# A change to a kernel

A Trainium2 kernel in raw Bass. Each change is traced through the code before it is run; then its result is given, and at the end why.

## The inputs

From the reference program:

~~~python
D_MODEL = 1024
BATCH = 1
SEQ = 256
DEPTH = 2
CHUNK = 64
Q_BLOCK = 128
P_DIM = 256
MLA_HEADS = 8
MLA_NOPE = 64
MLA_ROPE = 32
MLA_V = 64
Q_LORA = 256
KV_LORA = 256
ROPE_BASE = 10000.0
SB_HEADS = 8
SB_DIM = 64
FOX_HEADS = 16
FOX_DIM = 64
D_FF = ((-(-8 * D_MODEL // 3)) + 255) // 256 * 256
DEEPNORM_ALPHA = (2.0 * DEPTH) ** 0.25
DEEPNORM_BETA = (8.0 * DEPTH) ** -0.25
N_EVEN = (DEPTH + 1) // 2
N_ODD = DEPTH // 2
IN_A = Q_LORA + KV_LORA + MLA_ROPE
IN_B = 3 * SB_HEADS * SB_DIM
IN_C = 3 * FOX_HEADS * FOX_DIM + FOX_HEADS
MIX_A = MLA_HEADS * MLA_V + SB_HEADS * SB_DIM
MIX_C = FOX_HEADS * FOX_DIM
DEPTH_2 = 1
D_MIX = D_MODEL
RET_HEADS = 4
RET_DK = 128
RET_DV = 128
RET_CHUNK = 128
NSA_HEADS = 8
NSA_KV_GROUPS = 2
NSA_HPG = NSA_HEADS // NSA_KV_GROUPS
NSA_DH = 64
CMP_LEN = 32
CMP_STRIDE = 16
CMP_HID = 256
SEL_BLOCK = 64
SEL_TOPN = 16
WINDOW = 512
FORCED_SCORE = 1e9
ROPE_THETA = 10000.0
PEER_HEADS = 8
PEER_NKEYS = 128
PEER_TOPK = 16
PEER_DQ = 256
def setup_inputs(seed=0):
    out = dict(first_inputs(seed))
    for name, value in second_inputs(seed + 1).items():
        if name != "x":
            out[name + "_2"] = value
    return out
def setup_inputs(seed=0):
    import zlib
    import numpy as np
    out = dict(_drawn_inputs(seed))
    spreads = {}
    factors = {'a_q_norm': 8.0,
     'a_kv_norm': 8.0,
     'ple_b_gate': 8.0,
     'b_ada_2': 3.448,
     'g_norm_mix_2': 8.0,
     'pe_cmp_k_2': 8.0,
     'pe_cmp_v_2': 8.0,
     'w_cmp_k1_2': 3.569,
     'b_cmp_k1_2': 8.0,
     'w_cmp_k2_2': 3.546,
     'b_cmp_v1_2': 40.966,
     'g_norm_ffn_2': 7.647,
     'g_norm_final_2': 7.789}
    for name, (base, spread) in spreads.items():
        noise = np.random.default_rng([zlib.crc32(name.encode()), seed]).standard_normal(out[name].shape)
        drawn = base * np.exp(spread * noise) if base else spread * noise
        out[name] = __import__('jax').numpy.asarray(drawn.astype(out[name].dtype))
    for name, factor in factors.items():
        out[name] = (out[name] * factor).astype(out[name].dtype)
    return out
~~~

## The kernel

This version passes the check below. Parts that the changes do not touch are left out, as marked.

~~~python
from contextlib import ExitStack
import numpy as np
import concourse.bass as bass
from concourse import mybir
F32 = mybir.dt.float32
F32R = mybir.dt.float32r
U32 = mybir.dt.uint32
ALU = mybir.AluOpType
ACT = mybir.ActivationFunctionType
AX = mybir.AxisListType
ENG = mybir.EngineType
P = 128
S = 256
NT = S // P
D = 1024
KD = D // P
HALF = 512
# ... lines 18 to 20 left out
NH = 8
DH = 64
FOXH = 16
CHUNK = 64
NOPE, ROPE = 64, 32
QKD = NOPE + ROPE
# ... lines 27 to 32 left out
FIRST = 36
TB = 4
# ... lines 35 to 42 left out
KEEP = {}
EARLY = {}
VEC = {}
def _columns(table, spec):
    at = 0
# ... lines 48 to 63 left out
        self.e, self.sem, self.n, self.seen = engine, nc.alloc_semaphore(f"{name}_done"), 0, {}
    def did(self, instruction):
        instruction.then_inc(self.sem, 1)
        self.n += 1
        return (self.sem, self.n)
    def wait(self, *results):
        for r in results:
            if r is None:
                continue
            sem, value = r
            if self.seen.get(id(sem), 0) < value:
                self.e.wait_ge(sem, value)
                self.seen[id(sem)] = value
def build(nc, a, out):
# ... lines 78 to 80 left out
    T, C, V, G = pe.e, act.e, dve.e, pool.e
# ... lines 82 to 88 left out
    def sb(stack, name, shape, dt=F32):
        return stack.enter_context(nc.sbuf_tensor(name, shape, dt))
    def load(engine, dst, src, name):
        sem = nc.alloc_semaphore(f"ld_{name}")
        engine.dma_start(dst, src).then_inc(sem, 16)
        return (sem, 16)
    banks = base.enter_context(nc.psum_tensor("bank", [P, 8 * HALF], F32))
    bank = [banks[:, i * HALF:(i + 1) * HALF] for i in range(8)]
# ... lines 97 to 107 left out
    ident = keep[:, slice(*KEEP["ident"])]
# ... lines 109 to 168 left out
        T.matmul(o, left[0], right[0], start=start, stop=False, skip_group_check=True)
        T.matmul(o, left[0], right[1], start=False, stop=False, skip_group_check=True)
        return T.matmul(o, left[1], right[0], start=False, stop=stop, skip_group_check=True)
    operand = {"ready": []}
    def need_x(k):
        if operand["ready"]:
            pe.wait(operand["ready"][k // 2])
    first_token = {}
    def two_k(dst, j, nk, left, need, hold=False, by_token=False, meantime=None):
        def products(h, l):
            ks = (2 * j, 2 * j + 1)
            for k in ks:
                need(k)
            for a_, b_ in ((0, 0), (0, 1), (1, 0), (1, 1)):
                t, kk = (a_, b_) if by_token else (b_, a_)
                k, ts, cs = ks[kk], slice(t * P, (t + 1) * P), slice(kk * HALF, (kk + 1) * HALF)
# ... lines 185 to 191 left out
    def project(left, nk, dst, width=HALF, need=no_need, hold=False, by_token=False):
# ... lines 193 to 197 left out
        def products(h, l):
            for k in range(nk):
                for t in range(NT):
                    ts = slice(t * P, (t + 1) * P)
# ... lines 202 to 205 left out
    def feature_piece(dst, low=V):
# ... lines 207 to 246 left out
    def split_banks(banks, turned, gain, bias, tmp, lows):
        operand["ready"] = []
        highs = []
        for j in range(len(banks) + 1):
            if j < len(banks):
# ... lines 252 to 255 left out
                g = act.did(C.activation(tmp[:, k + 1, :], banks[j][:, S:2 * S], ACT.Identity, bias=bias(k + 1),
                                         scale=gain(k + 1)))
# ... lines 258 to 264 left out
                operand["ready"].append(dve.did(V.tensor_tensor(xl[:, 2 * i:2 * i + 2, :], src, xh[:, 2 * i:2 * i + 2, :],
                                                                ALU.subtract)))
# ... lines 267 to 285 left out
    def token_scale(st, t, stats_done):
# ... lines 287 to 290 left out
        G.wait_ge(*e)
        return pool.did(G.tensor_tensor(ln_rstd[:, t:t + 1], ln_var[:, t:t + 1], nhalf[:, 0:1], ALU.pow))
    def layer_norm(z, st, first, y, src, turn_banks, g, b, lows, meanwhile=None):
# ... lines 294 to 321 left out
        rms["first"] = dve.did(V.tensor_scalar(sv0[:, :], src, 1.0 / D, 1e-6, ALU.mult, ALU.add))
        rms["powers"] = {}
    def rms_token(ss, n, t, squared):
        V.wait_ge(*rms["first"])
# ... lines 326 to 328 left out
        G.wait_ge(*e)
        rms["powers"][t] = pool.did(G.tensor_tensor(rms["rr"][:, t:t + 1], rms["sv"][:, t:t + 1], nhalf[:, 0:1], ALU.pow))
    def x_block(t, g, r):
        gs = slice(g * HALF, (g + 1) * HALF)
# ... lines 333 to 335 left out
    def rope(dst, src, cos, sin, h, d, scope_tiles, ready, free=None):
# ... lines 337 to 343 left out
        dve.wait(*ready, free)
# ... lines 345 to 348 left out
        return pool.did(G.tensor_tensor(dst, tav, tbv, ALU.add)), m
    def values(o_banks, col, dv, w, v):
        T.matmul(o_banks[0][:, col:col + dv], w[:, 0:P], v[0], start=True, stop=True, skip_group_check=True)
        T.matmul(o_banks[1][:, col:col + dv], w[:, P:2 * P], v[0], start=True, stop=False, skip_group_check=True)
# ... lines 353 to 359 stand in the diff
    def new_operand():
        operand["ready"] = [None] * (KD // 2)
    def deliver(j, b, done):
# ... lines 363 to 366 left out
        operand["ready"][j] = dve.did(V.tensor_tensor(xl[:, 2 * j:2 * j + 2, :], src, xh[:, 2 * j:2 * j + 2, :],
                                                      ALU.subtract))
    def softmax_stream(units, mask, scale, scores, turns, outs, taken, give, masked, fill, opened=None, closing=None):
        n = name("ss")
        scope = ExitStack()
        sc = [sb(scope, f"{n}_s{i}", [P, 384]) for i in range(2)]
        pr = [sb(scope, f"{n}_p{i}", [P, 384]) for i in range(3)]
        pt = [sb(scope, f"{n}_t{i}", [P, 384]) for i in range(2)]
        nm = sb(scope, f"{n}_m", [P, len(units), NT])
        sums = sb(scope, f"{n}_sum", [P, len(units), NT])
        rec = sb(scope, f"{n}_rec", [P, len(units), NT])
        expd, normed, turned, moved, valued = {}, {}, {}, {}, {}
        for st in range(len(units) + 3):
            u = st
            if u < len(units):
                _, q, k, v, gate, _, _, ready = units[u]
                b = scores[u % 2]
                pe.wait(masked.get(u - 2), *ready())
                T.matmul(b[:, 0:P], q[:, 0:P], k[:, 0:P], start=True, stop=True, skip_group_check=True)
                scored = pe.did(T.matmul(b[:, P:3 * P], q[:, P:2 * P], k, start=True, stop=True,
                                         skip_group_check=True))
# ... lines 388 to 399 left out
            if 0 <= u < len(units):
# ... lines 401 to 410 left out
                normed[u] = [
                    dve.did(V.tensor_scalar(pr[u % 3][:, 0:P], pr[u % 3][:, 0:P], rec[:, u, 0:1], None, ALU.mult)),
                    pool.did(G.tensor_scalar(pr[u % 3][:, P:384], pr[u % 3][:, P:384], rec[:, u, 1:2], None, ALU.mult))]
            u = st - 2
            if 0 <= u < len(units):
                b = turns[u % 2]
                pe.wait(*normed[u], moved.get(u - 2))
                for c in range(3):
                    last = T.transpose(b[:, c * P:(c + 1) * P], pr[u % 3][:, c * P:(c + 1) * P], ident)
                turned[u] = pe.did(last)
                lane = dve if u % 2 else act
                lane.wait(turned[u], valued.get(u - 2))
                if u % 2:
                    moved[u] = dve.did(V.tensor_copy(pt[u % 2][:, :], b[:, 0:384]))
                else:
                    moved[u] = act.did(C.activation(pt[u % 2][:, :], b[:, 0:384], ACT.Copy))
            u = st - 3
            if 0 <= u < len(units):
                h, _, _, v, _, first, last_of_head, _ = units[u]
                b = outs[h // 4 % len(outs)]
                T.wait_ge(*moved[u])
                if h % 4 == 0 and first:
# ... lines 433 to 439 stand in the diff
        return scope
    def pair_turn(dst, src, ready, banks, scale=1.0, lane=None):
        done = {}
        for j in range(len(src) // 2):
            b = banks[j % len(banks)]
            pe.wait(*ready, done.get(j - len(banks)))
            for kk in range(2):
                for t in range(NT):
                    s = src[2 * j + kk](t)
                    last = T.transpose(b[0:s.shape[1], kk * S + t * P:kk * S + (t + 1) * P], s, ident)
            tr = pe.did(last)
            rows = s.shape[1]
            src_ = b[0:rows, :].rearrange("p (a t) -> p a t", a=2)
            if lane is dve:
                V.wait_ge(*tr)
                done[j] = dve.did(V.tensor_copy(dst[0:rows, 2 * j:2 * j + 2, :], src_))
            else:
                C.wait_ge(*tr)
                done[j] = act.did(C.activation(dst[0:rows, 2 * j:2 * j + 2, :], src_, ACT.Copy, scale=scale))
# ... lines 459 to 461 left out
    def cst(nm_, lo=0, n=None):
        b0, e0 = EARLY[nm_]
        return con[:, b0 + lo:(e0 if n is None else b0 + lo + n)]
# ... lines 465 to 470 left out
    xt_f = sb(layers, "x_feature_major", [P, KD, S])
# ... lines 472 to 493 left out
    for _ in range(11):
        idle = T.matmul(bank[7][:, 0:S], z[:, 0, 0:P], z[:, 0, 0:S], start=True, stop=True, skip_group_check=True)
    idled = pe.did(idle)
    for j in range(KD // 2):
        js = slice(2 * j, 2 * j + 2)
        act.wait(ld_xt[j])
        hi = act.did(C.activation(xh[:, js, :], xt_f[:, js, :], ACT.Copy))
        dve.wait(hi)
        operand["ready"].append(dve.did(V.tensor_tensor(xl[:, js, :], xt_f[:, js, :], xh[:, js, :], ALU.subtract)))
# ... lines 503 to 506 left out
    def load_behind(used, dst, src, nm_):
        G.wait_ge(s_used, used)
        return load(G, dst, src, nm_)
    def load_tables(used, first, after):
        lo, hi = EARLY[first][0], EARLY[after][0] if after else EARLY["_size"]
        return load_behind(used, con[:, lo:hi], a["early"][:, lo:hi], f"tables_{first}")
    ld_rope = load_tables(1, "cos_a", "chunked")
# ... lines 514 to 524 stand in the diff
        wz = [sb(scope, f"sb_w{i}", [P, 384]) for i in range(2)]
        heads_scope, scope = scope, ExitStack()
        ch = sb(scope, "c_h", [P, 4, S], F32R)
        cl = sb(scope, "c_l", [P, 4, S], F32R)
        cn = sb(scope, "c_n", [P, NT, HALF])
# ... lines 530 to 532 left out
        qa = sb(scope, "qa", [P, NT, NH, QKD])
        ka = sb(scope, "ka", [P, NT, NH, QKD])
        cT = qa[:, :, :, :].rearrange("p t h d -> p (t h d)")[:, 0:4 * S].rearrange("p (k t) -> p k t", k=4)
        kr_f = sb(scope, "kr_f", [ROPE, S])
# ... lines 537 to 555 stand in the diff
            C.wait_ge(*absd[h])
            ex[h] = act.did(C.activation(lz[:, h, :], az[h % 2][:, :], ACT.Exp, scale=-1.0))
        y = project((xh, xl), KD, bank[0:2])
        for lane in lanes:
# ... lines 560 to 571 left out
        for t in range(NT):
            normed.append(dve.did(V.tensor_tensor(
# ... lines 574 to 607 left out
        for t in range(NT):
            kc = pool.did(G.tensor_copy(ka[:, t, :, NOPE:QKD], kr_t[:, t:t + 1, :].broadcast_to([P, NH, ROPE])))
        later["c"] = load_behind(8, ada["silu_c"][:, :], a["c"].broadcast_to([P, D]), "c")
        sb_piece("k", 1, 5, moved["q", 0])
# ... lines 612 to 616 left out
        pe.wait(moved["k", 0], kr_read)
        y = project((ch[:, 0:2, :], cl[:, 0:2, :]), 2, [bank[2][:, 0:256], bank[6][:, 0:256]], 256)
        for t, b in ((0, 2), (1, 6)):
            qr, q_read = rope(qa[:, t, :, NOPE:QKD], bank[b][:, 0:256].rearrange("p (h d) -> p h d", h=NH),
                              cst("cos_a", t * ROPE, ROPE), cst("sin_a", t * ROPE, ROPE), NH, ROPE, rt, [y], kc if t == 0 else qr)
        y = project((ch[:, 2:4, :], cl[:, 2:4, :]), 2, bank[3:5])
        C.wait_ge(*y)
        for t in range(NT):
            kn = act.did(C.activation(ka[:, t, :, 0:NOPE], bank[3 + t][:, :].rearrange("p (h d) -> p h d", h=NH), ACT.Copy))
        pe.wait(moved["q", 1], qn)
# ... lines 627 to 633 stand in the diff
        sb_piece("k", 2, 6, q_read)
        sb_first(2, 5, ex[0])
        pe.wait(qr, qn)
        q1 = pair_turn(qT[:, 0:4, :], [lambda t, h=h: qa[:, t, h, :] for h in range(0, 4)], [vn], [bank[7], bank[0]])
        sb_piece("q", 3, 3, kn)
        sb_first(3, 1, ex[1])
        q2 = pair_turn(qT[:, 4:8, :], [lambda t, h=h: qa[:, t, h, :] for h in range(4, 8)], [q1], [bank[7], bank[0]])
        sb_piece("k", 3, 4, kn)
        sb_first(4, 5, ex[2])
        pe.wait(kc, kn)
        k1 = pair_turn(kT[:, 0:4, :], [lambda t, h=h: ka[:, t, h, :] for h in range(0, 4)], [q2], [bank[7], bank[0]])
        sb_first(5, 1, ex[3])
        pe.wait(moved["q", 2], moved["k", 2])
        y = project((xh, xl), KD, [bank[2][:, :], bank[6][:, :]])
        sb_first(6, 5, ex[4])
        sb_first(7, 1, ex[5])
# ... lines 650 to 656 stand in the diff
        release()
        scope.close()
        for lane in (pe, dve):
            lane.wait(later["masks"])
        later["x"] = load_behind(pos["q"], x[:, :, :], a["x_tm"], "x_tm")
        later["rows"] = load_behind(pos["q"], rows[:, :, :], a["rows0"].unsqueeze(0).broadcast_to([P, 5, D]), "rows0")
        later["tables"] = load_tables(pos["q"], "causal", None)
        new_operand()
        mixed, masked, scored, spz, cum, left, weighed, valued = {}, {}, {}, {}, {}, {}, {}, {}
        zb = [bank[5], bank[6]]
        def give(j, b, done):
            deliver(j, b, done)
            return operand["ready"][j]
# ... lines 670 to 675 left out
        def sb_sums(h):
            b = zb[h % 2]
            T.wait_ge(*spz[h])
            T.matmul(b[:, 0:384], cst("suffix"), lz[:, h, :], start=False, stop=False, skip_group_check=True)
            cum[h] = pe.did(T.matmul(b[:, P:S], ones, lz[:, h, S:384], start=False, stop=True, skip_group_check=True))
        def sb_left(h):
# ... lines 682 to 686 left out
            act.wait(valued.get(h - 2))
            weighed[h] = act.did(C.activation(wz[h % 2][:, :], az[h % 2][:, :], ACT.Exp))
        def sb_values(h):
            T.wait_ge(*weighed[h])
# ... lines 691 to 697 stand in the diff
            if st < NH:
                pe.wait(left.get(st - 2))
                scored[st] = sb_scores(st, zb[st % 2], False)
            if 0 <= st - 1 < NH:
                sb_sums(st - 1)
            if 0 <= st - 2 < NH:
                sb_values(st - 2)
            if st < NH:
# ... lines 706 to 714 stand in the diff
        heads_scope.close()
    def mixer_c(st, norm):
# ... lines 717 to 729 stand in the diff
        ml = sb(scope, "fox_mix_l", [P, KD, S], F32R)
        mixed, masked, split_mix, emptied = {}, {}, {}, {}
        QV = 256
        def give(j, b, done):
# ... lines 734 to 738 left out
        def v_piece(c, half, b):
            def products(h, l):
                for kk in range(4):
                    k = 4 * half + kk
                    need_x(k)
                    for t in range(NT):
                        ts = slice(t * P, (t + 1) * P)
                        last = mm3(bank[b][:, t * QV:(t + 1) * QV], (xh[:, k, ts], xl[:, k, ts]),
                                   (h[:, kk * QV:(kk + 1) * QV], l[:, kk * QV:(kk + 1) * QV]), k == 0 and t == 0, k == KD - 1)
                return last
            if half == 0:
                pe.wait(emptied.get(b))
# ... lines 751 to 758 stand in the diff
            y = feature_piece(bank[b][:, 0:S])
            C.wait_ge(*y)
            for odd in range(2):
                emptied[b] = copied[kind, 2 * m + odd] = act.did(
                    C.activation(dst[0:DH, 2 * m + odd, :], bank[b][odd * DH:(odd + 1) * DH, 0:S], ACT.Copy))
        def out_piece(g, j):
            b = bank[6:8] if g == 0 else bank[0:2]
            if j == 0 and g == 0:
                pe.wait(emptied[6], emptied[7])
            if j == 0 and g == 1:
                pe.wait(masked[FOXH - 2], masked[FOXH - 1])
            last = g == 1 and j == KD // 2 - 1
            mixed[g] = two_k(b, j, KD, (mh, ml), lambda k: pe.wait(split_mix[k // 2]), hold=j == KD // 2 - 1, by_token=last)
# ... lines 772 to 774 left out
        zf = dve.did(V.tensor_scalar(fz[:, :], bank[4][0:FOXH, 0:S], vcol("b_f")[0:FOXH, :], None, ALU.add))
# ... lines 776 to 778 left out
        ex = act.did(C.activation(fe[:, :], fa[:, :], ACT.Exp, scale=-1.0))
# ... lines 780 to 789 left out
        G.wait_ge(*cum)
        ld_cum = load(G, kT[DH:DH + 1, :, :], fcum[:, :], "fox_cum")
# ... lines 792 to 794 left out
        def fill(st):
# ... lines 796 to 827 left out
                head_piece("q", 7, 6)
                head_piece("k", 7, 7)
            elif st < 16:
# ... lines 831 to 839 stand in the diff
        for t in range(NT):
            residual_half(z, st, 0, t, mixed[0], bank[6 + t])
        out_piece(1, 3)
# ... lines 843 to 848 left out
    def ffn(st, scope, layer):
# ... lines 850 to 866 left out
        def tile(u, i):
# ... lines 868 to 871 left out
            for piece, g in ((0, ga), (1, gb)):
                if piece == 0:
                    if i is not None or u >= 3:
                        T.wait_ge(s_gate, 3 * n3 + 3 * (u - 3) + 1 if i is not None else 3 * (u - 3) + 1)
# ... lines 876 to 956 left out
    def ple(scope, layer, p_in, product0, ss):
        u = sb(scope, f"ple_u{layer}", [P, NT, D])
        sig, done, ready = {}, {}, []
# ... lines 960 to 1017 left out
        else:
            s_ = square(0, 1)
# ... lines 1020 to 1041 left out
    def load_rows(lo, hi, read):
        G.wait_ge(*read)
        return load(G, rows[:, lo:hi, :], a["rows1"][lo:hi].unsqueeze(0).broadcast_to([P, hi - lo, D]), f"rows1_{lo}")
    ada["next"] = None
    for layer in range(2):
        ada["every"] = 0
        scope = ExitStack()
        st = sb(scope, f"stats_mix{layer}", [P, NT, 2, 6])
        def norm1(first, y, src, layer=layer, st=st):
            dve.wait(later["rows" if layer == 0 else "rows01"])
            if layer == 0:
                dve.wait(idled)
# ... lines 1054 to 1068 left out
        scope = ExitStack()
        st = sb(scope, f"stats{layer}", [P, NT, 2, 6])
        first, y, sums, p_in = ffn(st, scope, layer)
# ... lines 1072 to 1100 left out
    def diagonals(dg, col):
        for k in range(KD):
            d_ = dve.did(V.tensor_scalar(dg[:, k, :], ident, mod[:, col + k:col + k + 1], None, ALU.mult))
        return d_
    def row_of(row, dg, ready):
        T.wait_ge(*ready)
# ... lines 1107 to 1111 left out
        for g in range(2):
            c = act.did(C.activation(row[:, g * HALF:(g + 1) * HALF], bank[6 + g][:, :], ACT.Copy))
        return row, c
    rms_operand(0, x, LAST, z, xt_f)
# ... lines 1116 to 1118 left out
    scope = ExitStack()
    ga1_row = sb(scope, "ga1", [P, D])
    row_diag = sb(scope, "row_diag", [P, KD, P])
    ss2 = sb(scope, "rms_ss2", [P, NT, 4])
    inner = ExitStack()
    QC = 256
    rtab = [sb(inner, f"rope_n{i}", [P, HALF]) for i in range(2)]
    rot = [sb(inner, f"rotated{i}", [P, NT, QC]) for i in range(4)]
    rv = sb(inner, "rv", [P, NT, HALF])
# ... lines 1128 to 1141 stand in the diff
    cmp2 = sb(inner, "cmp2", [P, 2, P + DH])
    ld_cmp2 = load(G, cmp2[:, :, :], a["cmp2"], "cmp2")
    shifted = sb(inner, "shifted", [P, 2, S])
    win = sb(inner, "win", [P, 16, 2, NCB])
    whole = {n: sb(inner, f"win_h_{n}", [P, 16, 2, NCB], F32R) for n in ("vc", "kc")}
    whole_l = {n: sb(inner, f"win_l_{n}", [P, 16, 2, NCB], F32R) for n in ("vc", "kc")}
# ... lines 1148 to 1151 left out
    vblk = sb(inner, "vblk", [P, 2, 4, DH])
# ... lines 1153 to 1160 left out
    rrs = sb(inner, "ret_rstd", [P, NT * RH])
    nh8 = sb(inner, "nh8", [P, NT * RH])
    zrow = sb(inner, "zero_row", [1, P], F32R)
    G.memset(hidv[:, :, :, :, :], 0.0)
# ... lines 1165 to 1170 stand in the diff
        two_banks = isinstance(b, tuple)
        def products(h, l):
            for k in range(k0, k0 + 4):
                need(k)
            for n_ in range(8):
                t, kk = (n_ // 4, n_ % 4) if by_token else (n_ % 2, n_ // 2)
                k, ts, cs = k0 + kk, slice(t * P, (t + 1) * P), slice(kk * QC, (kk + 1) * QC)
                dst = b[t][:, 0:QC] if two_banks else b[:, t * QC:(t + 1) * QC]
                last = mm3(dst, (left[0][:, k, ts], left[1][:, k, ts]), (h[:, cs], l[:, cs]),
                           k == 0 and (t == 0 or two_banks), k == KD - 1)
                if by_token and t == 0 and kk == 3:
                    first_token["done"] = pe.did(last)
            return last
        return step(products, hold=by_token, meantime=meantime)
# ... lines 1185 to 1187 left out
    def by_token(b):
        return b[:, :].rearrange("p (t c) -> p t c", t=NT)
    def rope_quarter(n, b, h, d, kind, y):
        hd = d // 2
        src = by_token(b)[:, :, 0:h * d].rearrange("p t (h d) -> p t h d", h=h)
        ta, tb = [r[:, 0:NT * h * d].rearrange("p (t h d) -> p t h d", t=NT, h=h) for r in rtab]
        cos = cst(f"cos_{kind}").rearrange("p (t d) -> p t d", t=NT).unsqueeze(2)
        sin = cst(f"sin_{kind}").rearrange("p (t d) -> p t d", t=NT).unsqueeze(2)
        V.wait_ge(*y)
        dve.wait(added.get("last"))
# ... lines 1198 to 1201 left out
        G.wait_ge(*read[n])
        return ta, tb
    def rotated_quarter(n, b, h, d, kind, y, r, free=None):
        rope_quarter(n, b, h, d, kind, y)
        pool.wait(free)
        added[n] = added["last"] = pool.did(G.tensor_tensor(rot[r][:, :, :].rearrange("p t c -> p (t c)"), rtab[0][:, :],
                                                            rtab[1][:, :], ALU.add))
    def turn_quarter(n, r, b, dst, free):
        pe.wait(added[n], free)
        for kk in range(2):
            for t in range(NT):
                last = T.transpose(b[:, kk * S + t * P:kk * S + (t + 1) * P], rot[r][:, t, kk * P:(kk + 1) * P], ident)
        tr = pe.did(last)
        C.wait_ge(*tr)
        turned_in[n] = act.did(C.activation(dst, b[:, :].rearrange("p (a t) -> p a t", a=2), ACT.Copy))
    def turn_key(n, b, ready, free):
        pe.wait(ready, free)
        for g in range(2):
            for t in range(NT):
                last = T.transpose(b[:, g * S + t * P:g * S + (t + 1) * P],
                                   kdup[n][:, t, g, :, :].rearrange("p a d -> p (a d)"), ident)
# ... lines 1223 to 1228 stand in the diff
                                          ta[:, t, 2 * i:2 * i + 2, :].unsqueeze(2).broadcast_to([P, 2, 2, DH]),
                                          tb[:, t, 2 * i:2 * i + 2, :].unsqueeze(2).broadcast_to([P, 2, 2, DH]), ALU.add))
        added[n] = added["last"] = k_
    def windows(n, pe_name):
        dve.wait(turned_in[n], (act.sem, act.n))
        V.tensor_copy(shifted[0:DH, :, :], kT[n][0:DH, :, :])
        V.memset(shifted[DH:P, :, S - 1:S], 0.0)
        sh = dve.did(V.tensor_copy(shifted[DH:P, :, 0:S - 1], kT[n][DH:P, :, 1:S]))
# ... lines 1237 to 1246 left out
        added["win", n] = dve.did(V.tensor_tensor(whole_l[n][:, :, :, :], win[:, :, :, :], whole[n][:, :, :, :],
# ... lines 1248 to 1250 left out
    rotated_quarter("nq0", bank[0], 4, DH, "n", y, 0)
    y = both(bank[1])
    ga1, ga1_done = row_of(ga1_row, row_diag, dg1)
    rotated_quarter("nq1", bank[1], 4, DH, "n", y, 1)
    y = both(bank[2])
    pair_ab = rope_quarter("kcs", bank[2], 4, DH, "n", y)
    doubled("kc", *pair_ab, 0)
    doubled("ks", *pair_ab, 1)
    turn_quarter("nq0", 0, bank[0], nqT[:, 0:2, :], read["nq0"])
    y = both(bank[3])
    C.wait_ge(*y)
    for t in range(NT):
# ... lines 1263 to 1275 stand in the diff
    sg_ = act.did(C.activation(gt_f[:, :], bank[5][0:3 * NH, 0:S], ACT.Sigmoid))
    windows("vc", "pe_v")
    turn_key("kc", bank[3], added["kc"], vs_in)
# ... lines 1279 to 1286 stand in the diff
    td = pe.did(last)
    C.wait_ge(*td)
    for t in range(NT):
        gd = act.did(C.activation(gt[:, t, :].rearrange("p (b h) -> p b h", b=3),
# ... lines 1291 to 1293 left out
    split_mix, masked, cmp_in, copied, decayed = {}, {}, {}, {}, {}
# ... lines 1295 to 1301 left out
    def cmp_piece(n, i, b):
        if i == 0:
            pe.wait(added["win", n])
        def products(h, l):
            for kk in range(4):
                k = 4 * i + kk
                cs = slice(kk * CMPH, (kk + 1) * CMPH)
# ... lines 1309 to 1332 left out
    def cmp_values(b):
        pe.wait(cmp_in["hid", "vc"], ld_cmp2)
# ... lines 1335 to 1345 left out
    def cmp_keys(b):
        pe.wait(cmp_in["hid", "kc"], ld_cmp2)
# ... lines 1348 to 1352 left out
        for odd in range(2):
# ... lines 1354 to 1356 left out
    def cmp_scores(b):
        pe.wait(cmp_in["k"])
        for t in range(NT):
            for m in range(NH // 2):
                last = T.matmul(b[:, t * S + m * 2 * NCB:t * S + (m + 1) * 2 * NCB], nqT[:, m, t * P:(t + 1) * P],
                                kc_pair[:, m // 2, :, :].rearrange("p a c -> p (a c)"), start=True, stop=True,
                                skip_group_check=True)
        s_ = pe.did(last)
        V.wait_ge(*s_)
# ... lines 1366 to 1405 left out
    def opened(g):
        pe.wait(zr)
        T.matmul(bank[4][:, :], zrow[:, :], xh[0:1, 0:2, :].rearrange("p a t -> p (a t)"), start=True, stop=False,
                 skip_group_check=True)
# ... lines 1410 to 1415 left out
    def ret_scores(h, b, free):
        pe.wait(turned_in["rq0"], turned_in["rq1"], turned_in["rk0"], turned_in["rk1"] if h >= 2 else None, free)
        T.matmul(b[:, 0:S], rkT[:, h, 0:P], rqT[:, h, :], start=True, stop=True, skip_group_check=True)
        decayed["scores", h] = pe.did(T.matmul(b[:, S:384], rkT[:, h, P:S], rqT[:, h, P:S], start=True, stop=True,
                                               skip_group_check=True))
# ... lines 1421 to 1423 left out
    def ret_values():
        pe.wait(*[decayed[h] for h in range(RH)], copied["rv0"], copied["rv1"])
# ... lines 1426 to 1430 left out
    def ret_stats():
        V.wait_ge(*copied["values"])
        for t in range(NT):
            for h in range(RH):
                c0 = t * QC + h % 2 * P
# ... lines 1436 to 1442 left out
        G.wait_ge(*e)
        copied["rstd"] = pool.did(G.tensor_tensor(rrs[:, :], rvr[:, :], nh8[:, :], ALU.pow))
    def ret_norm():
        V.wait_ge(*copied["rstd"])
        for h in range(RH):
            for t in range(NT):
                c0 = t * QC + h % 2 * P
# ... lines 1450 to 1452 left out
    def ret_gate(c):
        gs = slice(c * QC, (c + 1) * QC)
        V.wait_ge(*copied[f"rg{c}"])
        V.wait_ge(*copied["norm", c])
        copied["gated", c] = dve.did(V.tensor_tensor(rmix[:, :, gs], rmix[:, :, gs], rg[:, :, gs], ALU.mult))
    def ret_turn(c):
        b = bank[5 + c]
        T.wait_ge(*copied["gated", c])
# ... lines 1461 to 1467 left out
        copied[n] = act.did(C.activation(dst[:, :, c * QC:(c + 1) * QC], by_token(b), kind))
    product = {}
    outs_of = [bank[7], bank[5], bank[6], (bank[0], bank[1])]
    def out_piece(g, half, free=None, by_token=False, meantime=None):
        pe.wait(free)
        return quarter(outs_of[g], (mh, ml), 4 * half, lambda k: pe.wait(split_mix[k // 2]), by_token, meantime)
    def fill(st):
# ... lines 1475 to 1487 left out
        elif st == 3:
            cmp_row("vc", bank[5])
            pe.wait(turned_in["rq0"])
# ... lines 1491 to 1497 left out
        elif st == 5:
            cmp_row("kc", bank[6])
            pe.wait(turned_in["rq1"])
# ... lines 1501 to 1511 left out
        elif st == 8:
            rotated_quarter("rk1", bank[5], 2, RDK, "r", product["rk1"], 1, turned_in["nq1"])
            cmp_weights()
            pe.wait(turned_in["rk0"])
            product["rv0"] = both(bank[7])
        elif st == 9:
# ... lines 1518 to 1520 left out
            pe.wait(copied["rv0"])
# ... lines 1522 to 1526 left out
        elif st == 11:
# ... lines 1528 to 1530 left out
            pe.wait(copied["rv1"])
# ... lines 1532 to 1539 left out
        elif st == 13:
            copied_out("rg0", rg, 0, ACT.Silu, bank[7], product["rg0"])
            ret_stats()
            pe.wait(copied["rg0"])
# ... lines 1544 to 1552 left out
        elif st == 16:
            ret_turn(1)
            out_piece(0, 0, copied["rg1"])
        else:
# ... lines 1557 to 1573 stand in the diff
    def residual_quarter(g, y):
        gs = slice(g * QC, (g + 1) * QC)
        V.wait_ge(*y)
        m = dve.did(V.tensor_tensor(resid[g % 2][:, :, :], by_token(outs_of[g]),
                                    ga1[:, gs].unsqueeze(1).broadcast_to([P, NT, QC]), ALU.mult))
        V.wait_ge(*m)
        summed[g] = dve.did(V.tensor_tensor(x[:, :, gs], x[:, :, gs], resid[g % 2][:, :, :], ALU.add))
    def square_quarter(g, t, ready):
        gs = slice(g * QC, (g + 1) * QC)
        C.wait_ge(*ready)
        act.wait(squared.get((g - 2, t)))
        c0 = g % 2 * QC
        squared[g, t] = act.did(C.activation(rmix[:, t, c0:c0 + QC], x[:, t, gs], ACT.Square, accum_out=ss2[:, t, g:g + 1]))
# ... lines 1587 to 1593 left out
    for t in range(NT):
        s_ = square_quarter(2, t, summed[2])
    rms_begin(ss2, 3, s_)
    y = out_piece(3, 1, by_token=True)
# ... lines 1598 to 1619 left out
    WA = sb(peer, "weighted", [P, NE, S])
# ... lines 1621 to 1645 left out
    def down(q, s, u, n, first=False):
# ... lines 1647 to 1662 left out
    moved, scored, copied = {}, {}, {}
# ... lines 1664 to 1679 left out
    for st in range(2 * PH + 3):
# ... lines 1681 to 1683 left out
        elif 2 <= ph < 2 * PH:
            pe.wait(moved.get(ph - 3))
            if ph == 2:
                G.wait_ge(s_low, pos["q"] + AHEAD)
# ... lines 1688 to 1696 left out
        pe.wait(moved[ph], ld_keys, copied.get(ph - 2))
# ... lines 1698 to 1703 left out
        copied[ph] = act.did(C.activation(sc1[ph % 2], b2[:, 0:S].rearrange("p (t n) -> p t n", t=NT), ACT.Copy))
        dve.wait(copied[ph])
        for t in range(NT):
            s_, r_ = sc1[ph % 2][:, t, :], sc2[t]
# ... lines 1708 to 1718 left out
    act.wait(moved[2 * PH - 1], top[2 * PH - 1])
    rows = bank[7].rearrange("p (n w k) -> p n w k", w=2, k=TOPK)
    turned_in = act.did(C.activation(bank[7], V16.rearrange("p t n k -> p (t n k)"), ACT.Copy))
# ... lines 1722 to 1734 left out
    dve.wait(turned_in)
    at = 0
    for lo, n_a, n_b in ((0, 1, 16), (1, 3, 8), (4, 4, 4), (8, 8, 1)):
# ... lines 1738 to 1802 left out
    def turn_route(n_, src, ready, dst):
        pe.wait(ready)
# ... lines 1805 to 1809 left out
    scope = ExitStack()
# ... lines 1811 to 1845 left out
    def route_copy(g):
        lo = FIRST + g + 1
        C.wait_ge(s_wp, g + 1)
        C.activation(WA[:, lo:NE, TB * g:TB * g + TB], by_tile(g)[:, lo:NE, :], ACT.Copy).then_inc(s_wc, 1)
    def route_multiply(g):
        hi = FIRST + g + 1
        dst = WA[:, 0:hi, TB * g:TB * g + TB]
        V.wait_ge(s_wc, g + 1)
        V.wait_ge(s_gelu, hi)
        V.tensor_tensor(dst, dst, by_tile(g)[:, 0:hi, :], ALU.mult).then_inc(s_wm, 1)
# ... lines 1856 to 1908 left out
    def weigh(q, s, u, n, first=False):
# ... lines 1910 to 1923 left out
    def up(q, s, u, n):
        T.wait_ge(s_parts, n * 2 + (2 * u + 2))
        plain = isinstance(n, int)
        def products(h, l):
            for t in range(NT):
                ts = slice(t * P, (t + 1) * P)
# ... lines 1930 to 1942 left out
        weigh(q, s, u, n, first=i is None and u < 3)
# ... lines 1944 to 1984 left out
    G.wait_ge(s_low, pieces - RING + 1)
# ... lines 1986 to 2003 left out
    def last_scale(t):
# ... lines 2005 to 2009 left out
        G.wait_ge(*e)
# ... lines 2011 to 2044 left out
        both = lambda v: v.reshape(NT, P, d).transpose(1, 0, 2).reshape(P, NT * d)
# ... lines 2046 to 2054 left out
    seen = (ends[None, :] <= t[:, None]).reshape(NT, P, NCB).transpose(1, 0, 2).reshape(P, NT * NCB)
# ... lines 2056 to 2084 left out
def layouts(i):
# ... lines 2086 to 2124 left out
    k2, v2 = g["w_cmp_k2_2"][0], g["w_cmp_v2_2"][0]
# ... lines 2126 to 2147 left out
~~~

## The check

Each version is built for the chip and then run in the instruction-level simulator with its race detector on. The run must end, and the outputs must be finite and agree with the reference within bounds. A version can fail by a data race, a semaphore race, a deadlock, NaN or inf, wrong values, a read of memory that it has not written, or a refusal by the build. The simulator fills memory that was never written with NaN and refuses most reads of bytes that still belong to an earlier tile. The race detector takes semaphore waits and drains, with what follows from them, as order. Queue order serves between TensorE's matmuls and transposes, except in the row-tile case below; on another engine it does not order a compute instruction's write after an earlier compute instruction's read, whatever the distance. It also counts as data races, when nothing orders them, two engines on one PSUM bank and 32-partition quadrant, reads included; two matmuls from different row tiles of one tiling mode into one bank and quadrant; and two Pool instructions in which different Q7 cores both read or both write the same 16 partitions, the cores being counted from each operand's start partition. A wait on an engine's compute instruction covers its earlier compute instructions. Most reads of SBUF or PSUM bytes last written under another tensor's name are refused, padding included.

## Change 1, to the kernel above

~~~diff
--- before.py
+++ after.py
@@ -353,7 +353,14 @@
         return T.matmul(o_banks[1][:, col:col + dv], w[:, 2 * P:3 * P], v[1], start=False, stop=True,
                         skip_group_check=True)
     def head_region(b, h):
-        return b[(h % 2) * DH:(h % 2 + 1) * DH, (h // 2 % 2) * S:(h // 2 % 2 + 1) * S]
+        return b[:, (h // 2 % 2) * S:(h // 2 % 2 + 1) * S]
+    def apart(v, ts, lo=0, n=None):
+        return v[:, ts, lo * P:(v.shape[2] if n is None else (lo + n) * P)].rearrange("p t (h d) -> p t h d", d=P)[:, :, :, 0:DH]
+    def zero_between(v):
+        return pool.did(G.memset(v[:, :, :].rearrange("p t (h d) -> p (t h) d", d=P)[:, :, DH:P], 0.0))
+    def value_pair(v, s, h):
+        c0 = h * P - (h % 2) * DH
+        return v[:, s, c0:c0 + P]
     def values_T(o, w, v, first=True, last=True):
         T.matmul(o, v[0], w[:, 0:S], start=first, stop=False, skip_group_check=True)
         return T.matmul(o[:, P:S], v[1], w[:, S:384], start=False, stop=last, skip_group_check=True)
@@ -433,7 +440,8 @@
                     pe.wait(taken.get(h // 4 - len(outs)))
                     if opened:
                         opened(h // 4)
-                valued[u] = pe.did(values_T(head_region(b, h), pt[u % 2], v, first and not opened, last_of_head))
+                valued[u] = pe.did(values_T(head_region(b, h), pt[u % 2], v, h % 2 == 0 and first and not opened,
+                                           last_of_head))
                 if h % 4 == 3 and last_of_head:
                     taken[h // 4] = give(h // 4, b, closing(h // 4) if closing else valued[u])
             fill(st)
@@ -514,11 +522,11 @@
     later = {}
     def mixer_a():
         scope = ExitStack()
-        sbv = sb(scope, "sb_v", [P, NT, HALF])
-        va = sb(scope, "va", [P, NT, HALF])
+        sbv = xt_f[:, :, :].rearrange("p (t k) s -> p t (k s)", t=NT)
+        va = z
         qT = sb(scope, "qa_T", [P, NH, S])
         kT = sb(scope, "ka_T", [P, NH, S])
-        sqT = sb(scope, "sbq_T", [P, NH // 2, S])
+        sqT = sb(scope, "sbq_T", [P, NH, S])
         skT = sb(scope, "sbk_T", [P, NH // 2, S])
         lz = sb(scope, "sb_l", [P, NH, 384])
         az = [sb(scope, f"sb_a{i}", [P, 384]) for i in range(2)]
@@ -537,19 +545,29 @@
         kr_t = sb(scope, "kr_t", [P, NT, ROPE])
         rt = [sb(scope, f"rope_a{i}", [P, HALF]) for i in range(2)]
         moved, absd, ex = {}, {}, {}
+        for odd in range(2):
+            unused = slice((1 - odd) * DH, (2 - odd) * DH)
+            sq_zero = pool.did(G.memset(sqT[unused, odd:NH:2, :], 0.0))
+        G.wait_ge(*idled)
+        va_zero = zero_between(va)
+        pool.wait(operand["ready"][KD // 2 - 1])
+        sbv_zero = zero_between(sbv)
         def sb_piece(kind, m, b, free):
             pe.wait(free)
             y = feature_piece(bank[b][:, 0:S])
             C.wait_ge(*y)
-            dst, scale = (sqT, DH ** -0.5) if kind == "q" else (skT, 1.0)
-            moved[kind, m] = act.did(C.activation(dst[:, m, :], bank[b][:, 0:S], ACT.Copy, scale=scale))
+            if kind == "k":
+                moved[kind, m] = act.did(C.activation(skT[:, m, :], bank[b][:, 0:S], ACT.Copy))
+            else:
+                for odd in range(2):
+                    rs = slice(odd * DH, (odd + 1) * DH)
+                    moved[kind, m] = act.did(C.activation(sqT[rs, 2 * m + odd, :], bank[b][rs, 0:S], ACT.Copy, scale=DH ** -0.5))
         def sb_scores(h, b, stop):
-            rs = slice((h % 2) * DH, (h % 2) * DH + DH)
-            T.matmul(b[:, 0:S], skT[rs, h // 2, 0:P], sqT[rs, h // 2, :], start=True, stop=stop, skip_group_check=True)
-            return pe.did(T.matmul(b[:, S:384], skT[rs, h // 2, P:S], sqT[rs, h // 2, P:S], start=False, stop=stop,
+            T.matmul(b[:, 0:S], skT[:, h // 2, 0:P], sqT[:, h, :], start=True, stop=stop, skip_group_check=True)
+            return pe.did(T.matmul(b[:, S:384], skT[:, h // 2, P:S], sqT[:, h, P:S], start=False, stop=stop,
                                    skip_group_check=True))
         def sb_first(h, b, free):
-            pe.wait(moved["q", h // 2], moved["k", h // 2], free)
+            pe.wait(moved["q", h // 2], moved["k", h // 2], free, sq_zero)
             zd = sb_scores(h, bank[b], True)
             C.wait_ge(*zd)
             absd[h] = act.did(C.activation(az[h % 2][:, :], bank[b][:, 0:384], ACT.Abs))
@@ -627,7 +645,8 @@
         y = project((ch[:, 2:4, :], cl[:, 2:4, :]), 2, [bank[7][:, :], bank[0][:, :]])
         C.wait_ge(*y)
         for t, b in ((0, 7), (1, 0)):
-            vn = act.did(C.activation(va[:, t, :], bank[b][:, :], ACT.Copy))
+            vn = act.did(C.activation(apart(va, slice(t, t + 1)),
+                                      bank[b][:, :].rearrange("p (t h d) -> p t h d", t=1, h=NH), ACT.Copy))
         sb_first(0, 5, moved["k", 1])
         sb_piece("q", 2, 2, q_read)
         sb_first(1, 1, qn)
@@ -650,7 +669,8 @@
         k2 = pair_turn(kT[:, 4:8, :], [lambda t, h=h: ka[:, t, h, :] for h in range(4, 8)], [k1], [bank[7], bank[0]], lane=dve)
         V.wait_ge(*y)
         for t, b in ((0, 2), (1, 6)):
-            sv_in = dve.did(V.tensor_copy(sbv[:, t, :], bank[b][:, :]))
+            sv_in = dve.did(V.tensor_copy(apart(sbv, slice(t, t + 1)),
+                                          bank[b][:, :].rearrange("p (t h d) -> p t h d", t=1, h=NH)))
         for h0 in range(0, NH, 2):
             act.wait(ex[h0 + 1])
             ln = act.did(C.activation(lz[:, h0:h0 + 2, :], lz[:, h0:h0 + 2, :], ACT.Ln, bias=1.0))
@@ -691,7 +711,7 @@
             if h % 4 == 0:
                 pe.wait(operand["ready"][2 + h // 4 - 1] if h else sv_in)
             valued[h] = pe.did(values_T(head_region(bank[7], h), wz[h % 2],
-                                        [sbv[:, s, h * DH:(h + 1) * DH] for s in range(2)]))
+                                        [value_pair(sbv, s, h) for s in range(2)], h % 2 == 0))
             if h % 4 == 3:
                 deliver(2 + h // 4, bank[7], valued[h])
         def fill(st):
@@ -706,9 +726,9 @@
                 sb_softplus(st)
             if 0 <= st - 1 < NH:
                 sb_left(st - 1)
-        units = [(h, qT[0:QKD, h, :], kT[0:QKD, h, :], [va[:, s, h * DH:(h + 1) * DH] for s in range(2)],
+        units = [(h, qT[0:QKD, h, :], kT[0:QKD, h, :], [value_pair(va, s, h) for s in range(2)],
                   None, True, True, lambda: (q2, k2)) for h in range(NH)]
-        pe.wait(vn, k2, sv_in, absd[NH - 1])
+        pe.wait(vn, k2, sv_in, absd[NH - 1], va_zero, sbv_zero)
         inner = softmax_stream(units, cst("chunked"), QKD ** -0.5, bank[0:2], bank[2:4], [bank[4]], mixed, give, masked, fill)
         release()
         inner.close()
@@ -717,13 +737,14 @@
         scope = ExitStack()
         qT = sb(scope, "foxq_T", [P, FOXH, S])
         kT = sb(scope, "foxk_T", [P, FOXH, S])
-        vv = sb(scope, "fox_v", [P, NT, D])
+        vv = sb(scope, "fox_v", [P, NT, FOXH * P])
         fz = sb(scope, "fox_f", [FOXH, S])
         fa = sb(scope, "fox_a", [FOXH, S])
         fe = sb(scope, "fox_e", [FOXH, S])
         fone = sb(scope, "fox_one", [FOXH, S])
         fcum = sb(scope, "fox_cum", [FOXH, S])
         qone = pool.did(G.memset(qT[DH:DH + 1, :, :], 1.0))
+        vv_zero = zero_between(vv)
         copied = {}
         dve.wait(later["tables"])
         mh = sb(scope, "fox_mix_h", [P, KD, S], F32R)
@@ -751,8 +772,8 @@
             y = step(products)
             if half == 1:
                 C.wait_ge(*y)
-                emptied[b] = act.did(C.activation(vv[:, :, c * QV:(c + 1) * QV],
-                                                  bank[b][:, :].rearrange("p (t c) -> p t c", t=NT), ACT.Copy))
+                emptied[b] = act.did(C.activation(apart(vv, slice(0, NT), 4 * c, 4),
+                                                  bank[b][:, :].rearrange("p (t h d) -> p t h d", t=NT, h=4), ACT.Copy))
         def head_piece(kind, m, b):
             dst = qT if kind == "q" else kT
             pe.wait(emptied.get(b))
@@ -831,9 +852,9 @@
                 out_piece(0, st - 13)
             else:
                 out_piece(1, st - 16)
-        units = [(h, qT[0:DH + 1, h, :], kT[0:DH + 1, h, :], [vv[:, s, h * DH:(h + 1) * DH] for s in range(2)],
+        units = [(h, qT[0:DH + 1, h, :], kT[0:DH + 1, h, :], [value_pair(vv, s, h) for s in range(2)],
                   None, True, True,
-                  lambda h=h: (copied["q", h], copied["k", h], qone, ld_cum)) for h in range(FOXH)]
+                  lambda h=h: (copied["q", h], copied["k", h], qone, vv_zero, ld_cum)) for h in range(FOXH)]
         inner = softmax_stream(units, cst("causal"), DH ** -0.5, bank[0:2], bank[2:4], bank[4:6], split_mix, give,
                                masked, fill)
         out_piece(0, 3)
@@ -1128,14 +1149,15 @@
     rg = sb(inner, "rg", [P, NT, HALF])
     rmix = sb(inner, "ret_mix", [P, NT, HALF])
     kdup = {n: sb(inner, f"kdup_{n}", [P, NT, 2, 2, DH]) for n in ("kc", "vc", "ks", "kw")}
-    nvs = sb(inner, "nvs", [P, NT, P])
-    nvw = sb(inner, "nvw", [P, NT, P])
+    nvs = sb(inner, "nvs", [P, NT, 2, 3 * DH])
+    nvw = sb(inner, "nvw", [P, NT, 2, 3 * DH])
     gt_f = sb(inner, "gate_f", [3 * NH, S])
     gt = sb(inner, "gate_t", [P, NT, 3 * NH])
     rqT = sb(inner, "rqT", [P, RH, S])
     rkT = sb(inner, "rkT", [P, RH, S])
     nqT = sb(inner, "nqT", [P, NH // 2, S])
-    kT = {n: sb(inner, f"kT_{n}", [P, 2, S]) for n in kdup}
+    kT = {n: sb(inner, f"kT_{n}", [P, 2, S]) for n in ("kc", "vc")}
+    kTz = {n: sb(inner, f"kT_{n}", [P, 2, 2, S]) for n in ("ks", "kw")}
     att = [sb(inner, f"ret_w{h}", [P, 384]) for h in range(RH)]
     mh = sb(inner, "mix2_h", [P, KD, S], F32R)
     ml = sb(inner, "mix2_l", [P, KD, S], F32R)
@@ -1165,6 +1187,11 @@
     G.memset(kc_pair[:, :, :, :], 0.0)
     G.memset(pc_[:, :, :, :], 0.0)
     z1 = pool.did(G.memset(vblk[:, :, :, :], 0.0))
+    for vt in (nvs, nvw):
+        nv_zero = pool.did(G.memset(vt[:, :, :, :].rearrange("p t g (a d) -> p (t g) a d", a=3)[:, :, 0:3:2, :], 0.0))
+    for n in ("ks", "kw"):
+        for odd in range(2):
+            kz_zero = pool.did(G.memset(kTz[n][(1 - odd) * DH:(2 - odd) * DH, odd, :, :], 0.0))
     V.memset(nh8[:, :], -0.5)
     read, added, turned_in = {}, {}, {}
     def quarter(b, left, k0, need, by_token=False, meantime=None):
@@ -1223,6 +1250,17 @@
         tr = pe.did(last)
         C.wait_ge(*tr)
         turned_in[n] = act.did(C.activation(kT[n][:, :, :], b[:, :].rearrange("p (a t) -> p a t", a=2), ACT.Copy))
+    def turn_key_apart(n, b, ready, free):
+        pe.wait(ready, free)
+        for g in range(2):
+            for t in range(NT):
+                last = T.transpose(b[:, g * S + t * P:g * S + (t + 1) * P],
+                                   kdup[n][:, t, g, :, :].rearrange("p a d -> p (a d)"), ident)
+        tr = pe.did(last)
+        C.wait_ge(*tr)
+        even = act.did(C.activation(kTz[n][0:DH, 0, :, :], b[0:DH, :].rearrange("p (a t) -> p a t", a=2), ACT.Copy))
+        V.wait_ge(*even)
+        turned_in[n] = dve.did(V.tensor_copy(kTz[n][DH:P, 1, :, :], b[DH:P, :].rearrange("p (a t) -> p a t", a=2)))
     def doubled(n, ta, tb, i):
         for t in range(NT):
             k_ = pool.did(G.tensor_tensor(kdup[n][:, t, :, :, :],
@@ -1263,13 +1301,13 @@
         vdup = act.did(C.activation(kdup["vc"][:, t, :, :, :],
                                     bank[3][:, t * QC:t * QC + P].rearrange("p (g d) -> p g d", g=2).unsqueeze(2)
                                     .broadcast_to([P, 2, 2, DH]), ACT.Copy))
-    vs_in = act.did(C.activation(nvs[:, :, :], by_token(bank[3])[:, :, P:QC], ACT.Copy))
+    vs_in = act.did(C.activation(nvs[:, :, :, DH:P], by_token(bank[3])[:, :, P:QC].rearrange("p t (g d) -> p t g d", g=2), ACT.Copy))
     turn_quarter("nq1", 1, bank[1], nqT[:, 2:4, :], read["nq1"])
     y = both(bank[4])
     pair_ab = rope_quarter("kw", bank[4], 2, DH, "n", y)
     doubled("kw", *pair_ab, 0)
     act.wait(read["kw"])
-    vw_in = act.did(C.activation(nvw[:, :, :], by_token(bank[4])[:, :, P:QC], ACT.Copy))
+    vw_in = act.did(C.activation(nvw[:, :, :, DH:P], by_token(bank[4])[:, :, P:QC].rearrange("p t (g d) -> p t g d", g=2), ACT.Copy))
     turn_key("vc", bank[2], vdup, read["kcs"])
     f = feature_piece(bank[5][:, 0:S])
     C.wait_ge(*f)
@@ -1279,8 +1317,8 @@
     pe.wait(ga1_done)
     y = both(bank[6])
     rotated_quarter("rq0", bank[6], 2, RDK, "r", y, 2)
-    turn_key("ks", bank[0], added["ks"], turned_in["nq0"])
-    turn_key("kw", bank[1], added["kw"], turned_in["nq1"])
+    turn_key_apart("ks", bank[0], added["ks"], turned_in["nq0"])
+    turn_key_apart("kw", bank[1], added["kw"], turned_in["nq1"])
     pe.wait(sg_)
     for t in range(NT):
         last = T.transpose(bank[5][:, S + t * 32:S + t * 32 + 3 * NH], gt_f[:, t * P:(t + 1) * P], ident[0:3 * NH, 0:3 * NH])
@@ -1557,17 +1595,17 @@
             out_piece(st - 16, 0)
     units = []
     for h in range(NH):
-        rows_ = slice((h % 2) * DH, (h % 2 + 1) * DH)
+        own = slice(0, P) if h % 2 else slice(DH, 3 * DH)
         for branch, kn, vt in ((1, "ks", nvs), (2, "kw", nvw)):
-            units.append((h, nqT[rows_, h // 2, :], kT[kn][rows_, h // 4, :],
-                          [vt[:, s_, (h // 4) * DH:(h // 4 + 1) * DH] for s_ in range(2)],
+            units.append((h, nqT[:, h // 2, :], kTz[kn][:, h % 2, h // 4, :],
+                          [vt[:, s_, h // 4, own] for s_ in range(2)],
                           gt[:, :, branch * NH + h], branch == 1, branch == 2,
-                          lambda: (turned_in["ks"], turned_in["kw"])))
+                          lambda kn=kn: (turned_in[kn], kz_zero, nv_zero)))
     pe.wait(turned_in["nq0"], turned_in["nq1"], vs_in, vw_in, read["kw"], turned_in["vc"], turned_in["kc"])
     dve.wait(gd)
     stream_scope = softmax_stream(units, cst("causal"), DH ** -0.5, bank[0:2], bank[2:4], [bank[4]], {},
                                   lambda g, b, done: give(2 + g, b, done), masked, fill, opened, closing)
-    resid = [sb(stream_scope, f"gated_mix{i}", [P, NT, QC]) for i in range(2)]
+    resid = [rv[:, :, i * QC:(i + 1) * QC] for i in range(2)]
     pe.wait(masked[14], masked[15])
     summed, squared = {}, {}
     dve.wait(ga1_done)
~~~

### Trace

1. The hunks, in order.
- `head_region` spans all 128 partitions; new helpers `apart`, `zero_between` (Pool memset), `value_pair`.
- `softmax_stream`: `start` only on even heads.
- `mixer_a`: `sbv` becomes a view of `xt_f`, `va` becomes `z`, `sqT` doubles.
- Pool memsets on `sqT`, `va`, `sbv`; `sb_piece` copies q in halves; `sb_scores` uses K=128.
- `vn` and `sv_in` write through `apart`; `sb_values` and `units` use `value_pair`.
- `mixer_c`: `vv` is [128, 2, 2048], `vv_zero` added.
- Last mixer: `nvs`, `nvw` widen to 192 columns per group, `kTz` is new, Pool memsets, `turn_key_apart`, new `units`, `resid` aliases `rv`.

2. Shapes of the aliases. `xt_f` is [128, 8, 256]; the view `p t (k s)` is [128, 2, 1024]. `apart` cuts 1024 into 8 heads of 128 and keeps columns 0:64. `z[:, 0, 0:S]` shows `z` is three-dimensional; its allocation is left out. Eight heads need 1024 columns per token tile, and the `xt_f` view has exactly that.

3. `value_pair` by hand. h=0: c0=0, columns 0:128 = [v0, 0]. h=1: c0=64, columns 64:192 = [0, v1]. h=2: c0=256, [v2, 0]. h=7: c0=832, columns 832:960 = [zeros of head 6, v7]. For `vv`, h=15: c0=1856, ends at 1984 < 2048. The even head lands on output partitions 0:64, the odd one on 64:128, as the old `head_region` placed them.

4. Accumulation flags. Does the odd head add correctly with `start=False`? The Trainium skill, PSUM — Partial Sum Buffer, states that a first matmul clears the bits of the whole bank on the quadrants it writes, keeps the data, and that later matmuls add where bits are set. h=0 clears the bank, writes columns 0:256. h=1 adds zeros to rows 0:64 and v1 products onto the zero rows 64:128. h=2 clears the bits again, but heads 0 and 1 are finished and their data stays. h=3 adds into 256:512. In the last mixer `opened` writes zeros over all of `bank[4]` with `start=True`, and every head then adds. The sums are right.

5. `sqT` zeros. odd=0: rows 64:128 of heads 0,2,4,6; odd=1: rows 0:64 of heads 1,3,5,7. ScalarE writes the complementary bytes. The two memsets write different partition ranges, each counted from its own start, and under that counting different cores would have to meet on the same 16 partitions. Partitions 64:128 against 0:64 share none. `sb_first` waits on `sq_zero`, the second memset, which covers the first.

6. Pool memset against Pool memset. `sqT[64:128]` is a 64-partition operand starting at 64, so partitions 64:80 fall to core 0 when cores are counted from the start partition. `zero_between(va)` follows with a 128-partition operand starting at 0, where partitions 64:80 fall to core 4. Both instructions write partitions 64:80, with different cores. What stands between them: `G.wait_ge(*idled)`, a wait on a TensorE semaphore. `sq_zero` is incremented but Pool never waits on it before `va_zero`. The check counts as a race two Pool instructions in which different Q7 cores both write the same 16 partitions. As worded, the rule names partitions, not bytes, so this pair fits it. Whether the passing code holds such a pair is not printed: its Pool memsets shown start at 0, apart from the one-partition `qT[DH:DH + 1]`. This is a possible race.

7. `va_zero` on `z`. The readers printed are the 11 idle matmuls; `G.wait_ge(*idled)` closes them. The first writer of `z` is left out. Those matmuls read `z[:, 0, 0:256]`, so some instruction wrote it and TensorE waited for it, which orders it before the memset through `idled`.

8. `sbv_zero` on `xt_f`. Readers: ScalarE `hi` and the VectorE subtract for j=0..3. `pool.wait(operand["ready"][3])` covers all four subtracts, each of which waited on its `hi`, which waited on `ld_xt[j]`. Closed by that wait.

9. `vn` writes columns 0:64 of each head in `z`; the memset writes 64:128, disjoint bytes. The idle matmuls read those columns earlier, and `C.wait_ge(*y)` on a later TensorE result covers them. `sv_in` overwrites `xt_f` after VectorE's own subtracts read it. `V.wait_ge(*y)` is on `project((xh, xl), KD, ...)`, whose operands `xl` came from those subtracts through `need_x`, so TensorE waited on them earlier. The order follows transitively.

10. Later writers of `z` and `xt_f`. After the stream, `z` takes the residual and `xt_f` serves as scratch. Those lines are left out. They come behind the output projection, which waits on `deliver` results that follow the value matmuls.

11. `turn_key_apart`, bank sharing. ScalarE reads `b[0:64]`, VectorE reads `b[64:128]` after `V.wait_ge(*even)`. Quadrants differ and the reads are ordered. `turned_in[n]` is the VectorE copy and covers `even`. The first score into `bank[0]` waits on `turned_in["ks"]`, unit 1 into `bank[1]` on `turned_in["kw"]`. Each unit waits for the copy out of its own score bank, which closes the narrowed wait.

12. `kTz` zeros. odd=0 writes `kTz[n][64:128, 0]`, odd=1 writes `[0:64, 1]`. With K=128, `nqT[:, h // 2]` holds both heads, and the zero rows remove the other head. Before these memsets stand 128-partition Pool memsets (`hidv`, `vblk`, `nvs`, `nvw`) with no wait printed. `nv_zero` writes partitions 64:80 through core 4, and the next instruction, `kTz["ks"][64:128]`, writes them through core 0, back to back. This is the conflict of step 6 again, with no wait at all.

13. New tensors in reused SBUF. `vv_zero` in `mixer_c` is a Pool write, with no wait of its own, into bytes that an earlier scope used. `vv` grows by 8 KiB and shifts `mh`, `ml`. `nvs`, `nvw`, `kTz` are also zeroed at scope entry, and `nvw` and `kTz` sit at shifted addresses. The waits that free those bytes for Pool are left out; only `qone` and the older memsets beside them are printed. No printed line closes this write-after-read.

14. `nvs` slices. Odd head: 0:128 = [0, v]; even head: 64:192 = [v, 0]. Memset `0:3:2` zeroes blocks 0 and 2, and `vs_in` fills block 1. Every byte read is written.

15. `resid` on `rv`. `residual_quarter` writes `rv` on VectorE after `V.wait_ge(*y)` on an output product. TensorE read `rv` in `ret_values`, earlier in its queue, so the wait covers it. Space: the last mixer gains 2 KiB in values and 4 KiB in keys and loses 4 KiB of `resid`; the total cannot be formed.

16. Weighing. The arithmetic, flags and PSUM bank use hold. The open points are all orderings on Pool: first the `sqT[64:128]` memset against `va_zero` (step 6), then the entry memsets into reused SBUF (step 13), then the `kTz[64:128]` memsets beside full-width ones (step 12). None is closed by a printed line, though step 6 rests on reading the rule by partitions. A space refusal ranks below. The forecast is a data race reported on Pool memsets.

Verdict before the run: it fails with a data race (chance of passing: 42 in 100).

### Result

The version failed with a data race.

~~~text
RaceCondition: Serialization hazard (Pool instruction with Q7 core 0 writing SBUF partitions 64-79 then Pool instruction with Q7 core 4 writing SBUF partitions 64-79): the earlier instruction is Pool instruction #6 and engine Pool is only synchronized with Pool instructions through #4 when the current instruction issues; two Q7 cores both reading, or both writing, the same 16 SBUF partitions at the same time can corrupt data and hang the Pool engine (seen on trn2 hardware). Make the Pool engine wait for the earlier instruction's completion before it issues the current one.
Earlier instruction:
I-139 :  PL Memset out=[dt.float32@sbq_T_set+131072:[[2048, 64], [512, 4], [1, 256]]] mode=Const constant=0  update:S[pool_done]++1
Current instruction:
I-142 :  PL Memset wait:S[pe_done]>=1 out=[dt.float32@z_set+64:[[2048, 128], [128, 16], [1, 64]]] mode=Const constant=0  update:S[pool_done]++1
~~~

## Trying a fix

Step 6 found this: Pool instruction #6 (I-139) is the `odd` 0 memset of `sqT`, offset 131072 being partition 64; I-142 is `va_zero`, with Pool synchronized only through #4. Waiting on `sq_zero` cures it; `kTz` (step 12) and `qone` before `vv_zero` need waits too.

~~~diff
--- before.py
+++ after.py
@@ -550,4 +550,5 @@
             sq_zero = pool.did(G.memset(sqT[unused, odd:NH:2, :], 0.0))
         G.wait_ge(*idled)
+        pool.wait(sq_zero)
         va_zero = zero_between(va)
         pool.wait(operand["ready"][KD // 2 - 1])
@@ -745,4 +746,5 @@
         fcum = sb(scope, "fox_cum", [FOXH, S])
         qone = pool.did(G.memset(qT[DH:DH + 1, :, :], 1.0))
+        pool.wait(qone)
         vv_zero = zero_between(vv)
         copied = {}
@@ -1190,7 +1192,9 @@
     for vt in (nvs, nvw):
         nv_zero = pool.did(G.memset(vt[:, :, :, :].rearrange("p t g (a d) -> p (t g) a d", a=3)[:, :, 0:3:2, :], 0.0))
+    pool.wait(nv_zero)
     for n in ("ks", "kw"):
         for odd in range(2):
             kz_zero = pool.did(G.memset(kTz[n][(1 - odd) * DH:(2 - odd) * DH, odd, :, :], 0.0))
+    pool.wait(kz_zero)
     V.memset(nh8[:, :], -0.5)
     read, added, turned_in = {}, {}, {}
~~~

Each wait names an earlier Pool result, so it cannot deadlock, and it covers the memsets before it. All printed changes between a start at partition 64 and a full-width operand are then separated, on both sides of the `kTz` group. The build already found space. What remains is the risk of step 13: `vv_zero` and the last mixer's memsets write reused bytes behind waits in left-out lines. A pass is somewhat likelier than not. Chance of passing: 66 in 100.

The patched version passed the check.

The run confirms that waits on Pool's own results clear the reported pair, and no second fault showed; the patched version was not run on a chip. The patch cures the fault and keeps every memset. It gives up overlap among Pool memsets, slightly more than needed: `sq_zero` and `kz_zero` also cover the `odd` 1 memsets, which keep the same cores as a full-width operand. The waits at `vv_zero` and `kTz` were not tested singly.

## Why change 1 failed

The check and the message give the rule: cores are counted from each operand's start partition, and the hazard goes by partitions, so disjoint bytes do not excuse it. A wait on TensorE says nothing of a Pool instruction issued after the ones TensorE waited for. Before the change neither memset existed, so these lines had no such pair to protect. The message reports corruption and hangs seen on trn2.

The trace in hindsight. The forecast was right. Step 6 decided it; its doubt about partitions against bytes is settled for partitions. Step 15 is false in "gains 2 KiB in values": `nvs` and `nvw` each grow from 1 KiB to 3 KiB, 4 KiB together. The `kTz` pairs of step 12 have waits on both sides in the patched version. Step 6 noticed `qT[DH:DH + 1]`, yet no step paired `qone` with `vv_zero`, where the patch adds a wait. The reuse doubt of step 13 raised no report in the patched version, which keeps all the entry memsets. Step 9 credits `need_x`, though the `project` call it cites passes no `need`, whose default is `no_need`; the line of `project` that picks `need_x` when the left operand is `xh` is left out. Steps 2, 7, 10 and 13 rested on left-out lines.

To carry over. When a change adds a Pool instruction, count the Q7 cores of each operand from its start partition, and compare reads with reads and writes with writes against every Pool instruction, before or after it, that no wait or explicit drain separates from it, even on other tensors. Where different cores both read or both write the same 16 partitions, Pool must know that the earlier instruction has completed before it issues the later one, through a wait on its result, one that follows from it, or an explicit drain. Operands with the same start partition put the same cores on the same partitions.
